# A change to a kernel

A Trainium2 kernel in Tile for eight cores. Each change is traced through the code before it is run; then its result is given, and at the end why.

## The inputs

From the reference program:

~~~python
D_MODEL = 1024
BATCH = 1
SEQ = 512
DEPTH = 2
GRID_W = 64
CTX_LEN = 256
HEAD_DIM = 64
NA_HEADS = 8
NA_WIDTH = NA_HEADS * HEAD_DIM
WIN_R = 8
WIN_C = 16
GQA_Q_HEADS = 8
GQA_KV_HEADS = 2
GQA_GROUP = GQA_Q_HEADS // GQA_KV_HEADS
GQA_WIDTH = GQA_Q_HEADS * HEAD_DIM
GQA_KV_WIDTH = GQA_KV_HEADS * HEAD_DIM
Q_BLOCK = 128
ROPE_THETA = 10000.0
ROT_AXIS = HEAD_DIM // 2
EPS = 1e-6
SPLIT_SIZES = (NA_WIDTH, NA_WIDTH, GQA_KV_WIDTH, GQA_KV_WIDTH,
               NA_WIDTH, GQA_WIDTH, NA_WIDTH, GQA_WIDTH, D_MODEL, D_MODEL)
KV_COLS = 2 * NA_WIDTH + 2 * GQA_KV_WIDTH
IN_COLS = sum(SPLIT_SIZES)
kernel_name = "hybrid_na_gqa_prefix_dit"
_drawn_inputs = setup_float32
def setup_float32(seed: int = 0) -> dict:
    key = jax.random.key(0)
    ks = jax.random.split(key, 16)
    f32 = jnp.float32
    nrm = lambda k, shape, s: jax.random.normal(k, shape, f32) * s
    return {
        "x": nrm(ks[0], (BATCH, SEQ, D_MODEL), 1.0),
        "c": nrm(ks[1], (BATCH, D_MODEL), 1.0),
        "ctx": nrm(ks[2], (BATCH, CTX_LEN, D_MODEL), 1.0),
        "c_ctx": nrm(ks[3], (D_MODEL,), 1.0),
        "w_ada": nrm(ks[4], (DEPTH, D_MODEL, 3 * D_MODEL), D_MODEL ** -0.5),
        "b_ada": nrm(ks[5], (DEPTH, 3 * D_MODEL), 0.02),
        "norm_g": 1.0 + nrm(ks[6], (DEPTH, D_MODEL), 0.05),
        "w_in": nrm(ks[7], (DEPTH, D_MODEL, IN_COLS), D_MODEL ** -0.5),
        "q_norm_a": 1.0 + nrm(ks[8], (DEPTH, HEAD_DIM), 0.05),
        "k_norm_a": 1.0 + nrm(ks[9], (DEPTH, HEAD_DIM), 0.05),
        "q_norm_b": 1.0 + nrm(ks[10], (DEPTH, HEAD_DIM), 0.05),
        "k_norm_b": 1.0 + nrm(ks[11], (DEPTH, HEAD_DIM), 0.05),
        "rpb": nrm(ks[12], (DEPTH, NA_HEADS, 2 * WIN_R - 1, 2 * WIN_C - 1), 0.1),
        "w_o_a": nrm(ks[13], (DEPTH, NA_WIDTH, D_MODEL), NA_WIDTH ** -0.5),
        "w_o_b": nrm(ks[14], (DEPTH, GQA_WIDTH, D_MODEL), GQA_WIDTH ** -0.5),
        "w_out": nrm(ks[15], (DEPTH, D_MODEL, D_MODEL), D_MODEL ** -0.5),
    }
def setup_float32(seed=0):
    import zlib
    import numpy as np
    out = dict(_drawn_inputs(seed))
    spreads = {}
    factors = {'b_ada': 3.645,
     'norm_g': 3.98,
     'q_norm_a': 8.0,
     'k_norm_a': 8.0,
     'q_norm_b': 8.0,
     'k_norm_b': 8.0,
     'rpb': 8.0}
    for name, (base, spread) in spreads.items():
        noise = np.random.default_rng([zlib.crc32(name.encode()), seed]).standard_normal(out[name].shape)
        drawn = base * np.exp(spread * noise) if base else spread * noise
        out[name] = __import__('jax').numpy.asarray(drawn.astype(out[name].dtype))
    for name, factor in factors.items():
        out[name] = (out[name] * factor).astype(out[name].dtype)
    return out
def setup_inputs():
    return {k: jnp.asarray(v).astype(jnp.bfloat16) for k, v in setup_float32(0).items()}
~~~

## The kernel

This version passes the check below. Parts that the changes do not touch are left out, as marked.

~~~python
import numpy as np
import ml_dtypes
import concourse.tile as tile
import concourse.bass as bass
from concourse import mybir
AF = mybir.ActivationFunctionType
OP = mybir.AluOpType
AX = mybir.AxisListType
BF, F32, F32R, F16 = mybir.dt.bfloat16, mybir.dt.float32, mybir.dt.float32r, mybir.dt.float16
ALL = ("core_a", "core_b", "hbm")
G = [list(range(8))]
SL = [(0, 3), (1, 5), (3, 7), (5, 8)]
XL = [(0, 4), (0, 6), (2, 8), (4, 8)]
XO = [0, 4, 10, 16]
NEG = -1e30
LO, HI, FULL = slice(0, 64), slice(64, 128), slice(0, 128)
def input_shard_spec():
    return {
        "ctx": (None, ALL, None),
        "w_ada": (None, None, ALL),
        "b_ada": (None, ALL),
        "rpb": (None, ALL, None, None),
    }
def _tables():
# ... lines 25 to 37 left out
    row = (tok % 64) // 8
    inv = 1.0 / (10000.0 ** (np.arange(16, dtype=np.float32) / 16))
    rope = np.zeros((64, 2, 512), np.float32)
    for a, pos in enumerate((row, col)):
        ang = pos[None, :].astype(np.float32) * inv[:, None].astype(np.float32)
        for h in range(2):
            s = slice(h * 32 + a * 16, h * 32 + a * 16 + 16)
            rope[s, 0] = np.cos(ang)
            rope[s, 1] = np.sin(ang) if h == 0 else -np.sin(ang)
    rope = rope.reshape(64, 2, 8, 2, 32).transpose(0, 1, 3, 2, 4).reshape(64, 2, 2, 256)
    p = np.arange(128)
    kc0 = (p // 64) * 8 + p % 8
    mask = np.full((128, 20, 8), NEG, np.float32)
    for kt in range(4):
        for s in range(*XL[kt]):
            qc = s * 8 + np.arange(8)
            cs = np.clip(qc - 8, 0, 48)
            kc = 16 * kt + kc0
            ok = (kc[:, None] >= cs[None]) & (kc[:, None] < cs[None] + 16)
            mask[:, XO[kt] + s - XL[kt][0], :] = np.where(ok, 0.0, NEG)
    return cst, np.ascontiguousarray(rope), mask.reshape(128, 160).astype(ml_dtypes.bfloat16)
def kernel(tc, ins, outs):
    nc = tc.nc
    v, sc, gp, pe = nc.vector, nc.scalar, nc.gpsimd, nc.tensor
    out = outs[0]
    x, c, ctx, c_ctx = ins["x"], ins["c"], ins["ctx"], ins["c_ctx"]
    w_ada, b_ada, norm_g, w_in = ins["w_ada"], ins["b_ada"], ins["norm_g"], ins["w_in"]
    pid = nc.partition_id()
    cst_np, rope_np, mask_np = _tables()
    cst_d = nc.inline_tensor(cst_np, name="cst_d")
    rope_d = nc.inline_tensor(rope_np, name="rope_d")
    mask_d = nc.inline_tensor(mask_np, name="mask_d")
# ... lines 70 to 82 stand in the diff
        wada = T([128, 2, 8, 384], BF, "wada")
        wsrc = w_ada.rearrange("l (p k) c -> l p k c", p=128)
        cst = T([128, 512], BF, "cst")
        rows = T([32, 128], BF, "rows")
        rows2 = T([4, 128], BF, "rows2")
        xn = T([64, 1024], BF, "xn")
        cn = T([32, 1024], BF, "cn")
        nc.sync.dma_start(out=cv2[:, 0, :], in_=c[0, :].rearrange("(p k) -> p k", p=128))
        nc.scalar.dma_start(out=cv2[:, 1, :], in_=c_ctx[:].rearrange("(p k) -> p k", p=128))
        nc.sync.dma_start(out=wada[:, 0, 0:4], in_=wsrc[0, :, 0:4])
        nc.sync.dma_start(out=wada[:, 0, 4:8], in_=wsrc[0, :, 4:8])
        warm_ = T([128, 512], F16, "pt0")
        v.memset(warm_[:], 0.0)
        v.memset(rows[:], 0.0)
        nc.scalar.dma_start(out=rows[16:22, :], in_=b_ada[:, :].flatten().rearrange("(r p) -> r p", p=128))
# ... lines 98 to 110 stand in the diff
        WOUT = T([128, 8, 1024], BF, "WOUT")
        COLS = {"k": [(0, 1, 64), (1024, 4, 64)], "q": [(1280, 1, 64), (1792, 1, 64)],
                "v": [(512, 1, 64), (1152, 4, 64)], "z": [(2304, 1, 64), (2816, 1, 64)],
                "g": [(3328, 1, 128), (4352, 1, 128)]}
        def load_win(l, names):
            for nm in names:
                for i, (base, div, n) in enumerate(COLS[nm]):
                    off = (pid // div if div > 1 else pid) * n + base
                    nc.sync.dma_start(out=WC[nm][:, :, i * n:i * n + n],
                                      in_=w_in[l, :, bass.ds(off, n)].rearrange("(k p) c -> p k c", p=128))
        def conv(nm, e):
            if nm in "kq":
                e.tensor_copy(WF[nm][:, :, 0:64], WC[nm][:, :, 0:64])
                for h in range(2):
                    e.tensor_copy(WF[nm][:, :, 64 + 32 * h:96 + 32 * h].rearrange("p k (a j) -> p k a j", a=2),
                                  WC[nm][:, :, 64:128].rearrange("p k (a h j) -> p k h a j", a=2, h=2)[:, :, h])
            else:
                e.tensor_copy(WF[nm][:], WC[nm][:])
        def load_wo(l):
            for i in range(2):
# ... lines 131 to 140 stand in the diff
        def load_tb(l):
            for g2 in range(2):
                nc.sync.dma_start(out=TB[l][g2 * 64:g2 * 64 + 64].rearrange("p a b -> p (a b)"),
                                  in_=bass.AP(escr, (l * 16 + g2 * 8) * 480, [[32, 8], [480, 8], [1, 256]]))
        cf = T([128, 128], F32R, "cf")
        eps = T([128, 1], F32, "eps")
        vec = T([128, 32], F32, "vec")
        qkv = T([128, 4], F32, "qkv")
        XT = T([128, 8, 96], F32, "XT")
        XG = T([128, 8, 96], F32, "XG")
        c35 = T([128, 1], F32, "c35")
        QA, KA, QB, KB = (T([128, 768], F32R, n) for n in ("QA", "KA", "QB", "KB"))
        VA = T([128, 6, 128], F16, "VA")
        VB = T([128, 6, 128], F16, "VB")
        BIAS = T([128, 20, 8, 8], BF, "BIAS")
        MOD = [T([128, 8, 6], F32, f"MOD{l}") for l in range(2)]
        HF = [T([128, 8 * n, 8], F32R, f"HF{n}") for n in (64, 32)]
        AT = [T([128, 8, 96], F16, f"AT{l}") for l in range(2)]
        TG = [T([128, 8, 2, 96], F16, f"TG{l}") for l in range(2)]
        OUT_ = T([128, 8, 512], BF, "OUT")
        OUT = [OUT_[64 * i:64 * i + 64] for i in range(2)]
# ... lines 162 to 174 stand in the diff
        mbc = T([128, 4], BF, "mbc")
        vt = T([128, 768], F16, "vt")
# ... lines 177 to 182 stand in the diff
        t1 = [t[:] for t in sg]
        m1 = [T([128, 4, 96], F16, f"m1{i}") for i in range(2)]
        m2 = [T([128, 4, 96], F16, f"m2{i}") for i in range(2)]
        mg = T([128, 8, 96], F16, "mg")
        xf = T([128, 8, 64], BF, "xf")
        xo = T([128, 512], BF, "xo")
        cs_ = T([128, 2, 8], F32, "cs_")
        ce = T([128, 2, 8], F32, "ce")
        chl = T([128, 4, 8], F16, "chl")
        v.memset(eps[:], 1e-6)
# ... lines 193 to 199 stand in the diff
        v.tensor_copy(chl[:, 0:2], cs_[:])
# ... lines 201 to 218 stand in the diff
            def bcast(dst, src, **kw):
                s = next(sems)
                inc = cc.remote_dma_broadcast_einops(dst, src, remote_sem=s, **kw)
# ... lines 222 to 228 stand in the diff
                                  start=(k == 0), stop=(k == 7))
                mm = T([128, 3, 4], F32, f"mm{l}")
                my = T([128, 3, 2], F32, f"my{l}")
                v.tensor_copy(mm[:], mp)
                v.tensor_tensor(out=my[:], in0=mm[:, :, 0:2], in1=mm[:, :, 2:4], op=OP.add)
                v.tensor_tensor(out=my[:], in0=my[:], in1=vec[:, 16 + 3 * l:19 + 3 * l].unsqueeze(2).to_broadcast([128, 3, 2]), op=OP.add)
                bcast(MOD[l][:], my[:].rearrange("p a b -> p (a b)"), repeat="R p f -> S p R f")
            def mod_use(l):
                md = MOD[l][:].rearrange("p r (b q) -> p (r b) q", q=2)
                gs = T([128, 8, 2], F32, f"gs{l}")
                v.scalar_tensor_tensor(gs[:], md[:, 8:16], 1.0, vec[:, 8 * l:8 * l + 8].unsqueeze(2).to_broadcast([128, 8, 2]), op0=OP.add, op1=OP.mult)
# ... lines 240 to 268 stand in the diff
            def scale_x(l, bs, q):
                s, n = (slice(64, 96), 32) if q else (slice(0, 64), 64)
# ... lines 271 to 277 stand in the diff
                sc.activation(rs[:], rs[:], AF.Exp, scale=-0.5)
                bc = lambda t, q, n: t[:, :, q:q + 1].to_broadcast([128, 8, n])
                if l == 0:
                    mod_use(0)
                    scale_x(0, slice(0, 8), 1)
                    scale_x(0, slice(0, 8), 0)
                sh = mods[l][0]
                for q, t0, s in ((1, 0, slice(64, 96)), (0, 0, slice(0, 32)), (0, 32, slice(32, 64))):
                    d = hf[q][:, t0:t0 + 32].rearrange("p t b -> p b t")
                    v.tensor_tensor(out=ht[:, :, s], in0=XG[:, :, s], in1=rs[:, s].unsqueeze(1).to_broadcast([128, 8, 32]), op=OP.mult)
                    v.tensor_tensor(out=d, in0=ht[:, :, s], in1=bc(sh, q, 32), op=OP.add)
                bcast(hv[1].rearrange("p R t b -> p R (t b)"), hf[1][:].rearrange("p t b -> p (t b)"), repeat="R p f -> S p R f")
                for i in range(2):
                    ts = slice(32 * i, 32 * i + 32)
                    bcast(hv[0][:, :, ts].rearrange("p R t b -> p R (t b)"), hf[0][:, ts].rearrange("p t b -> p (t b)"), repeat="R p f -> S p R f")
                warm(20 if l else 14, on1024, sq[:].rearrange("p b t -> p (b t)")[:, 0:512])
            def bias_tables(l):
                for kt in range(4):
                    s0, s1 = SL[kt]
                    o = XO[kt] + s0 - XL[kt][0]
                    n = s1 - s0
                    hi = 32 - (s0 - (2 * kt - 1)) * 8
# ... lines 300 to 321 stand in the diff
                rc = lambda k: HF[1][:, :, k]
# ... lines 323 to 363 stand in the diff
                def sig_a(ps, e):
                    sc.activation(e, ps, AF.Relu, bias=c35[:])
                def sig_b(e):
                    sc.activation(e, e, AF.Exp, scale=-1.0, bias=c35[:])
# ... lines 368 to 563 stand in the diff
                            pe.matmul(oo[b // 4][i][:, b % 4, 0:n], lhsT=WO[r, h, b * 128:b * 128 + 128], rhs=AT[l][r, h, 0:n], start=(h == 0), stop=(h == 7))
                    if b % 4 == 3:
                        i = b // 4
                        bs = slice(4 * i, 4 * i + 4)
# ... lines 568 to 583 stand in the diff
                        v.scalar_tensor_tensor(XT[:, b, s], ot[:, s], gt[:, b, q:q + 1], XT[:, b, s], op0=OP.mult, op1=OP.add)
                    if l == 0:
                        sc.activation(sq[:, b], XT[:, b], AF.Square)
                        if b % 4 == 3:
                            for q in range(2):
                                scale_x(1, slice(b - 3, b + 1), q)
                    else:
# ... lines 591 to 606 stand in the diff
                (nc.sync if r % 2 else nc.scalar).dma_start(out=ov[r], in_=OUT[i][r * 8:r * 8 + 8])
~~~

## The check

Each version is built for the chip and then run in the instruction-level simulator with its race detector on. The run must end, and the outputs must be finite and agree with the reference within bounds. A version can fail by a data race, a semaphore race, a deadlock, NaN or inf, wrong values, a read of memory that it has not written, or a refusal by the build. The simulator fills memory that was never written with NaN and refuses most reads of bytes that still belong to an earlier tile. Tile gives a tile its slot at its first write; tiles of one tag take their slots in the order in which the code first writes them, while other ready work may be reordered; a deadlock over slots is found when the kernel is built.

## Change 1, to the kernel above

~~~diff
--- before.py
+++ after.py
@@ -70,13 +70,12 @@
     zero_d = nc.inline_tensor(np.zeros((2, 512), ml_dtypes.bfloat16), name="zero_d")
     rscr = nc.dram_tensor("rscr", (2, 512), BF, kind="Internal")
     escr = nc.dram_tensor("escr", (2, 16, 15, 32), BF, kind="Internal")
-    with tc.sbuf_pool(name="sb", bufs=1) as sb, tc.psum_pool(name="psA", bufs=1) as psA, \
-            tc.psum_pool(name="psB", bufs=4) as psB, tc.manual_schedule():
+    with tc.sbuf_pool(name="sb", bufs=1) as sb, tc.psum_pool(name="ps", bufs=1) as psp, \
+            tc.manual_schedule():
         sc.preload_act_table_set("natural_log_exp_and_others")
-        def wide(tag):
-            return psA.tile([128, 1024], F32, name=tag)
-        def bank():
-            return psB.tile([128, 512], F32, name="B")
+        PS = psp.tile([128, 4096], F32, name="PS")
+        def B(i):
+            return PS[:, 512 * i:512 * i + 512]
         def T(shape, dt, name):
             return sb.tile(shape, dt, name=name)
         cv2 = T([128, 2, 8], BF, "cv2")
@@ -98,13 +97,6 @@
         nc.scalar.dma_start(out=rows[0:16, :], in_=norm_g[:, :].flatten().rearrange("(r p) -> r p", p=128))
         nc.scalar.dma_start(out=cst[:], in_=cst_d[:, :])
         nc.sync.dma_start(out=xn[:], in_=x[0].rearrange("(r c) d -> r c d", c=64)[:, bass.ds(pid * 8, 8), :])
-        def late_loads():
-            nc.scalar.dma_start(out=cn[:], in_=ctx[0])
-            nc.scalar.dma_start(out=rscr[:, :], in_=zero_d[:, :])
-            nc.scalar.dma_start(out=rscr[:, 8:473], in_=ins["rpb"][:, 0].rearrange("l a b -> l (a b)"))
-            for r0, nm in ((0, "q_norm_"), (2, "k_norm_")):
-                for i in range(2):
-                    nc.scalar.dma_start(out=rows2[r0:r0 + 2, 64 * i:64 * i + 64], in_=ins[nm + "ab"[i]][:, :])
         WC = {n: T([128, 8, w], BF, "WC" + n) for n, w in (("k", 128), ("q", 128), ("v", 128), ("z", 128), ("g", 256))}
         WF = {n: T([128, 8, w], F32R, "WF" + n) for n, w in (("k", 128), ("q", 128), ("v", 128), ("z", 128), ("g", 256))}
         WO = T([128, 8, 1024], BF, "WO")
@@ -131,10 +123,16 @@
                 hs = slice(4 * i, 4 * i + 4)
                 nc.sync.dma_start(out=WO[0:64, hs], in_=ins["w_o_a"][l].rearrange("(h p) c -> p h c", p=64)[:, hs])
                 nc.sync.dma_start(out=WO[64:128, hs], in_=ins["w_o_b"][l].rearrange("(h p) c -> p h c", p=64)[:, hs])
+        def load_wout(l):
             for i in range(4):
                 hs = slice(2 * i, 2 * i + 2)
                 nc.sync.dma_start(out=WOUT[:, hs], in_=ins["w_out"][l].rearrange("(k p) c -> p k c", p=128)[:, hs])
+        nc.sync.dma_start(out=cn[:], in_=ctx[0])
         load_win(0, "kq")
+        for r0, nm in ((0, "q_norm_"), (2, "k_norm_")):
+            for i in range(2):
+                nc.sync.dma_start(out=rows2[r0:r0 + 2, 64 * i:64 * i + 64], in_=ins[nm + "ab"[i]][:, :])
+        nc.sync.dma_start(out=rscr[:, :], in_=zero_d[:, :])
         rope = T([128, 2, 2, 256], F32, "rope")
         mask = T([128, 20, 8], BF, "mask")
         TB = [T([128, 8, 32], BF, f"TB{l}") for l in range(2)]
@@ -162,13 +160,14 @@
         hv = [HF[q][:].rearrange("p (R t) b -> p R t b", R=8) for q in range(2)]
         ident, on1024, bd64 = cst[:, 0:128], cst[:, 128:256], cf[:]
         zt = T([128, 768], F32, "zt")
+        fill = T([128, 2, 768], F32, "fill")
+        rt = T([128, 2, 2, 512], F32, "rt")
         sq = T([128, 8, 96], BF, "sq")
         rs = T([128, 96], F32, "rs")
         ht = zt[:].rearrange("p (b t) -> p b t", b=8)
         hf = [T([128, n, 8], F32R, f"hf{n}") for n in (64, 32)]
         sqk = [T([128, 512], F32R, f"sqk{i}") for i in range(2)]
         rq = [T([128, 512], F32, f"rq{i}") for i in range(2)]
-        nb = [T([128, 512], F32, f"nb{i}") for i in range(2)]
         pt = [warm_] + [T([128, 512], F16, f"pt{i}") for i in range(1, 6)]
         mm_ = T([128, 4], F32, "mm_")
         ma, mb, mc = (T([128, 4], BF, n) for n in ("ma", "mb", "mc"))
@@ -177,6 +176,7 @@
         sz = T([128, 768], F32, "sz")
         lnd = T([128, 768], F32, "lnd")
         t2 = [lnd[:, 0:512], zt[:, 0:512]]
+        gb = T([128, 512], F16, "gb")
         att = T([128, 768], F16, "att")
         tg = [T([128, 8, 2, n], F16, f"tg{n}") for n in (64, 32)]
         sg = [T([128, 512], F32, f"sg{i}") for i in range(2)]
@@ -193,7 +193,6 @@
         v.memset(c35[:], 35.0)
         v.tensor_scalar(cs_[:], cv2[:], -1.0, 80.0, op0=OP.mult, op1=OP.min)
         sc.activation(ce[:], cs_[:], AF.Exp)
-        late_loads()
         v.tensor_scalar(ce[:], ce[:], 1.0, None, op0=OP.add)
         v.reciprocal(ce[:], ce[:])
         v.tensor_tensor(out=cs_[:], in0=cv2[:], in1=ce[:], op=OP.mult)
@@ -201,18 +200,19 @@
         v.tensor_tensor(out=chl[:, 2:4], in0=cs_[:], in1=chl[:, 0:2], op=OP.subtract)
         v.tensor_copy(cf[:], cst[:, 256:384])
         def warm(n, lhsT, rhs):
-            w = bank()
+            w = B(3)
             for i in range(n):
                 pe.matmul(w[:, 0:rhs.free_size()], lhsT=lhsT, rhs=rhs, start=True, stop=True)
         warm(11, warm_[:, 0:128], warm_[:])
-        gp.memset(zt[:], 0.0)
-        for t, s in ((QA, HI), (QB, LO), (KA, HI), (KB, LO)):
-            gp.tensor_copy(t[s, :], zt[s, :])
-        gp.memset(VA[:], 1.0)
-        gp.memset(VB[:], 1.0)
-        gp.memset(zt[:], 1.0)
-        gp.tensor_copy(KA[64:65, :], zt[64:65, :])
-        gp.tensor_copy(KB[0:1, :], zt[0:1, :])
+        def fill_const():
+            gp.memset(VA[:], 1.0)
+            gp.memset(VB[:], 1.0)
+            gp.memset(fill[:, 0, :], 0.0)
+            gp.memset(fill[:, 1, :], 1.0)
+            for t, s in ((QA, HI), (QB, LO), (KA, HI), (KB, LO)):
+                gp.tensor_copy(t[s, :], fill[s, 0, :])
+            gp.tensor_copy(KA[64:65, :], fill[64:65, 1, :])
+            gp.tensor_copy(KB[0:1, :], fill[0:1, 1, :])
         shared = [t[:] for t in MOD + HF + AT + TG + [OUT_]]
         with tc.collective(replica_groups=G, shared_outs=shared, sems=20) as cc:
             sems = iter(cc.sems)
@@ -222,7 +222,7 @@
                 cc.wait_inc(s, inc, acquire=[dst])
             mods = {}
             def mod_part(l):
-                mp = bank()[:, 0:12].rearrange("p (b q) -> p b q", b=3)
+                mp = B(1)[:, 0:12].rearrange("p (b q) -> p b q", b=3)
                 for b in range(3):
                     for k in range(8):
                         pe.matmul(mp[:, b], lhsT=wada[:, l, k, b * 128:b * 128 + 128], rhs=chl[:, :, k],
@@ -240,29 +240,29 @@
                 gth = T([128, 8, 2], F32, f"gth{l}")
                 v.tensor_scalar(gth[:], md[:, 16:24], 0.5, None, op0=OP.mult)
                 mods[l] = (md[:, 0:8], gs, gth)
-            vps = bank()
+            vps = B(4)
             pe.matmul(vps[:, 0:32], lhsT=rows[:], rhs=ident[0:32, 0:32], start=True, stop=True)
             v.tensor_copy(vec[:], vps[:, 0:32])
             mod_part(0)
             nc.sync.dma_start(out=rope[64:128], in_=rope_d[:, :, :, :])
+            nc.sync.dma_start(out=rscr[:, 8:473], in_=ins["rpb"][:, 0].rearrange("l a b -> l (a b)"))
+            load_win(0, "vz")
             nc.sync.dma_start(out=mask[:], in_=mask_d[:, :].rearrange("p (s c) -> p s c", c=8))
-            load_win(0, "vz")
-            conv("k", gp)
-            conv("q", gp)
+            for l in range(2):
+                nc.sync.dma_start(out=escr[l], in_=bass.AP(rscr, l * 512, [[1, 16], [31, 15], [1, 32]]))
+            load_tb(0)
             qb_ = T([128, 4], BF, "qb_")
-            xps = wide("OA")[:].rearrange("p (b t) -> p b t", b=8)
+            xps = PS[:, 2048:3072].rearrange("p (b t) -> p b t", b=8)
             for b in range(8):
                 pe.matmul(xps[:, b, 0:64], lhsT=xn[:, b * 128:b * 128 + 128], rhs=ident[0:64, 0:64], start=True, stop=True)
                 pe.matmul(xps[:, b, 64:96], lhsT=cn[:, b * 128:b * 128 + 128], rhs=ident[0:32, 0:32], start=True, stop=True)
             sc.activation(sq[:], xps[:, :, 0:96], AF.Square)
             v.tensor_copy(XT[:], xps[:, :, 0:96])
-            for l in range(2):
-                nc.scalar.dma_start(out=escr[l], in_=bass.AP(rscr, l * 512, [[1, 16], [31, 15], [1, 32]]))
             def make_qkv():
-                pr = bank()
+                pr = B(6)
                 pe.matmul(pr[:, 0:4], lhsT=rows2[:], rhs=ident[0:4, 0:4], start=True, stop=True)
                 v.tensor_copy(qb_[:], pr[:, 0:4])
-                pr2 = bank()
+                pr2 = B(7)
                 pe.matmul(pr2[:, 0:4], lhsT=cst[:, 384:512], rhs=qb_[:], start=True, stop=True)
                 v.tensor_scalar(qkv[:, 0:2], pr2[:, 0:2], 0.125, None, op0=OP.mult)
                 v.tensor_copy(qkv[:, 2:4], pr2[:, 2:4])
@@ -271,7 +271,7 @@
                 gs = mods[l][1]
                 v.tensor_tensor(out=XG[:, bs, s], in0=XT[:, bs, s], in1=gs[:, bs, q:q + 1].to_broadcast([128, bs.stop - bs.start, n]), op=OP.mult)
             def norm_h(l):
-                ms = bank()
+                ms = B(1)
                 for k in range(8):
                     pe.matmul(ms[:, 0:96], lhsT=on1024, rhs=sq[:, k], start=(k == 0), stop=(k == 7))
                 sc.activation(rs[:], ms[:, 0:96], AF.Ln, bias=eps[:])
@@ -300,22 +300,30 @@
                     src = TB[l][:, ::-1, hi - 8 * n:hi][:, :, ::-1].rearrange("p r (s c) -> p s r c", c=8)
                     gp.tensor_tensor(out=BIAS[:, o:o + n], in0=src,
                                      in1=mask[:, o:o + n].unsqueeze(2).to_broadcast([128, n, 8, 8]), op=OP.add)
-            conv("v", gp)
             for l in range(2):
                 cq = l == 0
                 xc = lambda t: t[:, 0:512].rearrange("p (R t) -> p R t", R=8)
                 if l == 0:
+                    conv("k", gp)
+                    conv("q", gp)
                     norm_h(0)
+                    conv("v", gp)
+                    conv("z", gp)
+                    fill_const()
+                    gp.memset(BIAS[:], NEG)
+                    bias_tables(0)
                     make_qkv()
-                    conv("z", gp)
-                    load_tb(0)
                     sc.activation(WC["g"][0:1, 0, 0:1], HF[1][0:1, 0, 0:1].bitcast(F32), AF.Copy)
                     load_win(0, "g")
                     nc.sync.dma_start(out=wada[:, 1], in_=wsrc[1])
+                    load_wo(0)
+                    load_win(1, "kqvz")
+                    load_wout(0)
                     load_tb(1)
-                    load_wo(0)
-                    gp.memset(BIAS[:], NEG)
-                    bias_tables(0)
+                    load_win(1, "g")
+                for a in range(2):
+                    for j, gi in ((0, 2 + l), (1, l)):
+                        v.tensor_scalar(rt[HI, a, j].rearrange("p (i t) -> p i t", i=2), rope[HI, a], qkv[HI, gi:gi + 1], None, op0=OP.mult)
                 def px(dst, nm, rhs, off=0):
                     for k in range(8):
                         pe.matmul(dst, lhsT=WF[nm][:, k, off:off + 128], rhs=rhs(k), start=(k == 0), stop=(k == 7))
@@ -323,41 +331,35 @@
                 rx = lambda i: (lambda k: hv[0][:, :, 32 * i:32 * i + 32, k])
                 rfull = lambda k: HF[0][:, :, k]
                 xi = lambda t, i: t.rearrange("p (R t) -> p R t", R=8)
-                def kq_bank(rhs, q):
-                    ps = bank()
+                def kq(ps, rhs, q):
                     px(ps[:, 0:256], "k", rhs)
                     if q:
                         px(ps[:, 256:512], "q", rhs)
-                    return ps
-                def chain1(ps, n, i):
+                def sumsq(n, i):
+                    pe.matmul(B(5)[:, 0:n], lhsT=bd64, rhs=sqk[i % 2][:, 0:n], start=True, stop=True)
+                    sc.activation(rq[i % 2][:, 0:n], B(5)[:, 0:n], AF.Ln, bias=eps[:])
+                    sc.activation(rq[i % 2][:, 0:n], rq[i % 2][:, 0:n], AF.Exp, scale=-0.5)
+                def square(ps, n, i):
                     sc.activation(sqk[i % 2][:, 0:n], ps[:, 0:n], AF.Square)
-                    ss = bank()
-                    pe.matmul(ss[:, 0:n], lhsT=bd64, rhs=sqk[i % 2][:, 0:n], start=True, stop=True)
-                    sc.activation(rq[i % 2][:, 0:n], ss[:, 0:n], AF.Ln, bias=eps[:])
-                    sc.activation(rq[i % 2][:, 0:n], rq[i % 2][:, 0:n], AF.Exp, scale=-0.5)
                 KQ = ((KA, KB, 2 + l, slice(0, 256)), (QA, QB, l, slice(256, 512)))
                 def scale(dst, ps, r, cols, gi, part):
                     v.scalar_tensor_tensor(dst, ps[part, cols], qkv[part, gi:gi + 1], r[part, cols], op0=OP.mult, op1=OP.mult)
+                r8 = lambda t: t.rearrange("p (R t) -> p R t", R=8)
                 def scale3(dst, ps, r, cols, gi, part):
-                    v3 = lambda t: t.rearrange("p (R t) -> p R t", R=8)
-                    v.scalar_tensor_tensor(dst, v3(ps[part, cols]), qkv[part, gi:gi + 1], v3(r[part, cols]), op0=OP.mult, op1=OP.mult)
+                    v.scalar_tensor_tensor(dst, r8(ps[part, cols]), qkv[part, gi:gi + 1], r8(r[part, cols]), op0=OP.mult, op1=OP.mult)
                 def chunk(t, i, part):
                     return t[part, 0:512].rearrange("p (R h t) -> p R h t", R=8, h=2)[:, :, i, :]
-                def rope_b(i, ps, r):
-                    for j, (TA, TB_, gi, cols) in enumerate(KQ):
-                        scale(nb[i][HI, cols], ps, r, cols, gi, HI)
-                    n2 = nb[i][:].rearrange("p (a t) -> p a t", a=2)
-                    cos = lambda s: rope[s, 0, i].unsqueeze(1).to_broadcast([s.stop - s.start, 2, 256])
-                    sin = lambda s: rope[s, 1, i].unsqueeze(1).to_broadcast([s.stop - s.start, 2, 256])
+                def rope_b(i, ps):
                     o2 = lambda t: t.rearrange("p (a t) -> p a t", a=2)
                     a, b = slice(64, 96), slice(96, 128)
-                    gp.tensor_tensor(out=o2(t2[i])[a], in0=n2[b], in1=sin(b), op=OP.mult)
-                    v.tensor_tensor(out=o2(t2[i])[b], in0=n2[a], in1=sin(a), op=OP.mult)
-                    gp.tensor_tensor(out=o2(t1[i])[HI], in0=n2[HI], in1=cos(HI), op=OP.mult)
-                def rope_add(i):
+                    tb = lambda f, s: rt[s, f, :, 256 * i:256 * i + 256]
+                    v.tensor_tensor(out=o2(t1[i][HI]), in0=o2(ps[HI]), in1=tb(0, HI), op=OP.mult)
+                    v.tensor_tensor(out=o2(t2[i][a]), in0=o2(ps[b]), in1=tb(1, b), op=OP.mult)
+                    v.tensor_tensor(out=o2(t2[i][b]), in0=o2(ps[a]), in1=tb(1, a), op=OP.mult)
+                    gp.tensor_tensor(out=t1[i][HI], in0=t1[i][HI], in1=t2[i][HI], op=OP.add)
+                def rope_s(i, r):
                     for TA, TB_, gi, cols in KQ:
-                        v3 = lambda t: t[HI, cols].rearrange("p (R t) -> p R t", R=8)
-                        (v if i else gp).tensor_tensor(out=chunk(TB_, i, HI), in0=v3(t1[i]), in1=v3(t2[i]), op=OP.add)
+                        gp.tensor_tensor(out=chunk(TB_, i, HI), in0=r8(t1[i][HI, cols]), in1=r8(r[HI, cols]), op=OP.mult)
                 def pieces(nm, out_, rhs, off, ks):
                     for k in ks:
                         pe.matmul(out_, lhsT=WF[nm][:, k, off:off + 128], rhs=rhs(k), start=(k == 0), stop=(k == 7))
@@ -368,196 +370,217 @@
                     sc.activation(e, e, AF.Ln, bias=1.0)
                 def sig_c(dst, e):
                     sc.activation(dst, e, AF.Exp, scale=-1.0)
-                def mrow(TQ, srow, cols, cm, mr=None):
-                    mr = bank()
-                    n = len(cm)
+                def mrow(b, row, cm, e=None):
+                    mr = B(b)
                     for t, m in enumerate(cm):
                         pe.matmul(mr[0:1, t * 128:t * 128 + 128], lhsT=m, rhs=ident, start=True, stop=True)
-                    sc.activation(TQ[srow:srow + 1, cols], mr[0:1, 0:n * 128], AF.Copy, scale=-1.0)
-                def max_a(qt):
-                    ps = bank()
+                def max_a(qt, b):
+                    ps = B(b)
                     ks = range(max(0, 2 * qt - 1), min(8, 2 * qt + 3))
                     n = len(ks) * 64
                     q = QA[0:64, qt * 128:qt * 128 + 128]
+                    pe.matmul(ps[:, n:n + 256], lhsT=q, rhs=KA[0:64, 512:768], start=True, stop=True)
                     pe.matmul(ps[:, 0:n], lhsT=q, rhs=KA[0:64, ks[0] * 64:ks[0] * 64 + n], start=True, stop=False)
                     for i, s in enumerate(ks):
                         kt, half = s // 2, s % 2
                         o = XO[kt] + 2 * qt - XL[kt][0]
                         pe.matmul(ps[:, i * 64:i * 64 + 64], lhsT=BIAS[:, o:o + 2].rearrange("p a b c -> p (a b c)"),
                                   rhs=ident[:, half * 64:half * 64 + 64], start=False, stop=(i == len(ks) - 1))
-                    pe.matmul(ps[:, n:n + 256], lhsT=q, rhs=KA[0:64, 512:768], start=True, stop=True)
                     v.reduce_max(ma[:, qt:qt + 1], ps[:, 0:n + 256], axis=AX.X)
-                def probs(i, TQ, TK, kt, q0, q1, bias):
-                    st = bank()
+                def max_b(t, b, pc_):
+                    q = QB[64:128, t * 128:t * 128 + 128]
+                    pe.matmul(pc_, lhsT=q, rhs=KB[64:128, 512:768], start=True, stop=True)
+                    pe.matmul(B(b), lhsT=q, rhs=KB[64:128, 0:512], start=True, stop=True)
+                    v.reduce_max(mb[:, t:t + 1], B(b), axis=AX.X)
+                def max_bc(t, ps):
+                    v.reduce_max(mbc[:, t:t + 2], ps.rearrange("p (t k) -> p t k", t=2), axis=AX.X)
+                def max_c(i, TQ, TK, part, b):
+                    for t in range(2):
+                        pe.matmul(B(b)[:, 256 * t:256 * t + 256], lhsT=TQ[part, 512 + t * 128:640 + t * 128], rhs=TK[part, 512:768], start=True, stop=True)
+                def max_cr(i, b):
+                    v.reduce_max(mc[:, 2 * i:2 * i + 2], B(b).rearrange("p (t k) -> p t k", t=2), axis=AX.X)
+                def probs(i, b, TQ, TK, kt, q0, q1, bias):
+                    st = B(b)
                     n = q1 - q0
                     if bias is not None:
                         pe.matmul(st[:, 0:n], lhsT=ident, rhs=bias, start=True, stop=False)
                     pe.matmul(st[:, 0:n], lhsT=TK[:, kt * 128:kt * 128 + 128], rhs=TQ[:, q0:q1], start=(bias is None), stop=True)
                     sc.activation(pt[i][:, 0:n], st[:, 0:n], AF.Exp)
                 KTS = (4, 5, 0, 1, 2, 3)
-                def pa(i):
+                def pa(i, b):
                     kt = KTS[i]
                     if kt < 4:
                         s0, s1 = SL[kt]
                         o = XO[kt] + s0 - XL[kt][0]
-                        probs(i, QA, KA, kt, s0 * 64, s1 * 64, BIAS[:, o:o + s1 - s0].rearrange("p a b c -> p (a b c)"))
+                        probs(i, b, QA, KA, kt, s0 * 64, s1 * 64, BIAS[:, o:o + s1 - s0].rearrange("p a b c -> p (a b c)"))
                     else:
-                        probs(i, QA, KA, kt, 0, 512, None)
+                        probs(i, b, QA, KA, kt, 0, 512, None)
                 def pva(i):
                     kt = KTS[i]
                     s0, s1 = SL[kt] if kt < 4 else (0, 8)
                     pe.matmul(oa[:, s0 * 64:s1 * 64], lhsT=VA[:, kt], rhs=pt[i][:, 0:(s1 - s0) * 64], start=(i == 0), stop=(i == 5))
-                def pb(i):
-                    probs(i, QB, KB, KTS[i], 0, 512, None)
+                def pb(i, b):
+                    probs(i, b, QB, KB, KTS[i], 0, 512, None)
                 def pvb(i):
                     pe.matmul(ob[:, 0:512], lhsT=VB[:, KTS[i]], rhs=pt[i][:], start=(i == 0), stop=(i == 5))
-                def post_a(o_, num, den, cols):
-                    sc.activation(lnd[num, cols], o_[den, cols], AF.Ln)
+                def inv(o_, num, den, cols):
+                    sc.activation(lnd[num, cols], o_[den], AF.Ln)
                     sc.activation(lnd[num, cols], lnd[num, cols], AF.Exp, scale=-1.0)
-                def post_b(o_, num, den, cols):
-                    v.tensor_tensor(out=lnd[num, cols], in0=lnd[num, cols], in1=sz[num, cols], op=OP.mult)
-                    v.tensor_tensor(out=att[num, cols], in0=lnd[num, cols], in1=o_[num, cols], op=OP.mult)
-                def max_b(t, pc_):
-                    ps = bank()
-                    q = QB[64:128, t * 128:t * 128 + 128]
-                    pe.matmul(ps[:], lhsT=q, rhs=KB[64:128, 0:512], start=True, stop=True)
-                    pe.matmul(pc_[:, 256 * (t % 2):256 * (t % 2) + 256], lhsT=q, rhs=KB[64:128, 512:768], start=True, stop=True)
-                    v.reduce_max(mb[:, t:t + 1], ps[:], axis=AX.X)
-                    if t % 2:
-                        v.reduce_max(mbc[:, t - 1:t + 1], pc_[:].rearrange("p (t k) -> p t k", t=2), axis=AX.X)
-                def max_c(i, TQ, TK, part):
-                    ps = bank()
-                    for t in range(2):
-                        pe.matmul(ps[:, 256 * t:256 * t + 256], lhsT=TQ[part, 512 + t * 128:640 + t * 128], rhs=TK[part, 512:768], start=True, stop=True)
-                    return lambda: v.reduce_max(mc[:, 2 * i:2 * i + 2], ps[:].rearrange("p (t k) -> p t k", t=2), axis=AX.X)
+                def gate(o_, num, cols):
+                    v.tensor_tensor(out=sz[num, cols], in0=sz[num, cols], in1=o_[num], op=OP.mult)
+                def post(num, cols):
+                    v.tensor_tensor(out=att[num, cols], in0=lnd[num, cols], in1=sz[num, cols], op=OP.mult)
                 nz = 768 if cq else 512
                 X, XC = slice(0, 512), slice(512, 768)
-                pc = kq_bank(rc, cq)
-                vt_ = wide("OA")[:, 0:768]
-                px(vt_[:, XC], "v", rc)
-                chain1(pc, 512 if cq else 256, 0)
-                px0 = kq_bank(rx(0), True)
+                pc, p0, p1 = B(4), B(6), B(7)
+                nc_ = 512 if cq else 256
+                vt_, zw = PS[:, 0:768], PS[:, 1024:1792]
+                kq(pc, rc, cq)
+                square(pc, nc_, 0)
+                pieces("v", vt_[:, XC], rc, 0, range(0, 6))
+                sumsq(nc_, 0)
+                pieces("v", vt_[:, XC], rc, 0, range(6, 8))
+                kq(p0, rx(0), True)
+                square(p0, 512, 1)
                 for TA, TB_, gi, cols in KQ[:2 if cq else 1]:
                     scale(TA[LO, XC], pc, rq[0], cols, gi, LO)
                     scale(TB_[HI, XC], pc, rq[0], cols, gi, HI)
-                zw = wide("OB")
-                if cq:
-                    px(zw[:, XC], "z", rc)
-                chain1(px0, 512, 1)
-                px1 = kq_bank(rx(1), True)
-                rope_b(0, px0, rq[1])
+                if cq:
+                    pieces("z", zw[:, XC], rc, 0, range(0, 5))
+                sumsq(512, 1)
+                rope_b(0, p0)
+                kq(p1, rx(1), True)
+                square(p1, 512, 0)
                 for TA, TB_, gi, cols in KQ:
-                    scale3(chunk(TA, 0, LO), px0, rq[1], cols, gi, LO)
-                rope_add(0)
-                pieces("v", vt_[:, X], rfull, 0, range(0, 4))
-                chain1(px1, 512, 0)
-                if cq:
-                    max_c(0, QA, KA, LO)()
-                pieces("v", vt_[:, X], rfull, 0, range(4, 6))
-                if cq:
-                    max_c(1, QB, KB, HI)()
-                pieces("v", vt_[:, X], rfull, 0, range(6, 8))
-                pieces("z", zw[:, X], rfull, 0, range(0, 8))
+                    scale3(chunk(TA, 0, LO), p0, rq[1], cols, gi, LO)
+                rope_s(0, rq[1])
+                if cq:
+                    pieces("z", zw[:, XC], rc, 0, range(5, 8))
+                pieces("z", zw[:, X], rfull, 0, range(0, 1 if cq else 2))
+                sumsq(512, 0)
+                rope_b(1, p1)
+                pieces("z", zw[:, X], rfull, 0, range(1 if cq else 2, 8))
                 for TA, TB_, gi, cols in KQ:
-                    scale3(chunk(TA, 1, LO), px1, rq[0], cols, gi, LO)
-                rope_b(1, px1, rq[0])
-                sc.activation(vt[:], vt_, AF.Copy)
+                    scale3(chunk(TA, 1, LO), p1, rq[0], cols, gi, LO)
+                rope_s(1, rq[0])
+                zr = XG[:].rearrange("p b t -> p (b t)")
+                sig_a(zw[:, 0:nz], zr[:, 0:nz])
+                sc.activation(sz[:, 0:nz], zr[:, 0:nz], AF.Exp, scale=-1.0, bias=c35[:])
                 if l == 0:
                     conv("g", gp)
-                zr = XG[:].rearrange("p b t -> p (b t)")
-                sig_a(zw[:, 0:nz], zr[:, 0:nz])
-                for t in range(4):
-                    max_a(t)
-                sc.activation(sz[:, 0:nz], zr[:, 0:nz], AF.Exp, scale=-1.0, bias=c35[:])
-                vp = wide("OA")[:, 0:768].rearrange("p (t c) -> p t c", t=6)
+                pieces("v", vt_[:, X], rfull, 0, range(0, 4))
+                max_a(0, 4)
+                pieces("v", vt_[:, X], rfull, 0, range(4, 6))
+                max_a(1, 5)
+                pieces("v", vt_[:, X], rfull, 0, range(6, 8))
+                max_a(2, 6)
+                sc.activation(vt[:], vt_, AF.Copy)
+                max_a(3, 7)
+                max_b(0, 4, B(2)[:, 0:256])
+                vp = vt_.rearrange("p (t c) -> p t c", t=6)
                 for t in range(6):
                     pe.matmul(vp[:, t], lhsT=vt[:, t * 128:t * 128 + 128], rhs=ident, start=True, stop=True)
-                rope_add(1)
+                mrow(3, QA[64:65, X], [ma[:, t:t + 1] for t in range(4)])
+                sc.activation(QA[64:65, X], B(3)[0:1, :], AF.Copy, scale=-1.0)
+                max_b(1, 5, B(2)[:, 256:512])
+                max_bc(0, B(2))
                 sc.activation(VA[:, :, 0:64], vp[:, :, 0:64], AF.Copy)
+                pa(0, 6)
                 sc.activation(VB[:, :, 64:128], vp[:, :, 64:128], AF.Copy)
-                mrow(QA, 64, X, [ma[:, t:t + 1] for t in range(4)])
-                pc01 = bank()
-                max_b(0, pc01)
-                pa(0)
-                max_b(1, pc01)
-                pa(1)
+                pa(1, 7)
+                oa, ob, oc = B(0), B(2), B(1)
+                max_b(2, 4, B(3)[:, 0:256])
+                pva(0)
+                pa(2, 6)
+                max_b(3, 5, B(3)[:, 256:512])
+                max_bc(2, B(3))
+                v.tensor_tensor(out=mb[:], in0=mb[:], in1=mbc[:], op=OP.max)
+                pva(1)
+                pa(3, 7)
+                pva(2)
+                pa(4, 4)
+                pva(3)
+                pa(5, 6)
+                pva(4)
+                if cq:
+                    max_c(0, QA, KA, LO, 2)
+                    max_cr(0, 2)
+                pva(5)
+                mrow(5, None, [mb[:, t:t + 1] for t in range(4)])
+                v.tensor_scalar(QB[0:1, X], B(5)[0:1, :], -1.0, None, op0=OP.mult)
                 sc.activation(sz[:, 0:nz], sz[:, 0:nz], AF.Ln, bias=1.0)
-                oa = wide("OA")[:, 0:768]
-                ob = wide("OB")[:, 0:768]
-                pva(0)
-                pc23 = bank()
-                max_b(2, pc23)
-                pa(2)
-                pva(1)
-                max_b(3, pc23)
-                pa(3)
-                pva(2)
-                v.tensor_tensor(out=mb[:], in0=mb[:], in1=mbc[:], op=OP.max)
-                pa(4)
-                pva(3)
-                pa(5)
-                sig_c(sz[:, 0:nz], sz[:, 0:nz])
+                sc.activation(sz[:, 0:nz], sz[:, 0:nz], AF.Exp, scale=-1.0)
                 gp.tensor_scalar(zr[:, 0:nz], zr[:, 0:nz], -35.0, None, op0=OP.add)
                 gp.tensor_tensor(out=sz[:, 0:nz], in0=sz[:, 0:nz], in1=zr[:, 0:nz], op=OP.mult)
-                pva(4)
-                pva(5)
-                if cq:
-                    mr = bank()
-                    for t in range(4):
-                        pe.matmul(mr[0:1, t * 128:t * 128 + 128], lhsT=mc[:, t:t + 1], rhs=ident, start=True, stop=True)
-                    sc.activation(QA[64:65, XC], mr[0:1, 0:256], AF.Copy, scale=-1.0)
-                    sc.activation(QB[0:1, XC], mr[0:1, 256:512], AF.Copy, scale=-1.0)
+                if cq:
+                    max_c(1, QB, KB, HI, 7)
+                    max_cr(1, 7)
+                pieces("g", B(3), rfull, 0, range(0, 2))
+                pb(0, 4)
+                pb(1, 6)
+                pb(2, 5)
+                if cq:
+                    mrow(1, None, [mc[:, t:t + 1] for t in range(4)])
+                pvb(0)
+                pb(3, 7)
+                if cq:
+                    v.tensor_scalar(QA[64:65, XC], B(1)[0:1, 0:256], -1.0, None, op0=OP.mult)
+                    v.tensor_scalar(QB[0:1, XC], B(1)[0:1, 256:512], -1.0, None, op0=OP.mult)
+                v.reciprocal(lnd[LO, X], oa[HI])
+                pvb(1)
+                pb(4, 4)
+                pvb(2)
+                pb(5, 6)
+                pvb(3)
+                if cq:
                     ptc = [T([128, 512], F16, f"ptc{i}") for i in range(2)]
-                    for i in range(2):
-                        st = bank()
+                    for i, b in ((0, 5), (1, 7)):
+                        st = B(b)
                         for j, (TQ, TK) in enumerate(((QA, KA), (QB, KB))):
                             pe.matmul(st[:, 256 * j:256 * j + 256], lhsT=TK[:, 512 + i * 128:640 + i * 128], rhs=TQ[:, XC], start=True, stop=True)
-                        sc.activation(ptc[i][:], st[:], AF.Exp)
-                mr = bank()
-                for t in range(4):
-                    pe.matmul(mr[0:1, t * 128:t * 128 + 128], lhsT=mb[:, t:t + 1], rhs=ident, start=True, stop=True)
-                v.tensor_scalar(QB[0:1, X], mr[0:1, :], -1.0, None, op0=OP.mult)
-                if cq:
-                    for j, (V_, o_) in enumerate(((VA, oa), (VB, ob))):
+                pvb(4)
+                pvb(5)
+                if cq:
+                    sc.activation(ptc[0][:], B(5), AF.Exp)
+                inv(ob, HI, LO, X)
+                if cq:
+                    sc.activation(ptc[1][:], B(7), AF.Exp)
+                    for j, V_ in enumerate((VA, VB)):
                         for i in range(2):
-                            pe.matmul(o_[:, XC], lhsT=V_[:, 4 + i], rhs=ptc[i][:, 256 * j:256 * j + 256], start=(i == 0), stop=(i == 1))
-                v.reciprocal(lnd[LO, X], oa[HI, X])
-                pb(0)
-                pb(1)
-                pb(2)
-                for i in range(6):
-                    if i + 3 < 6:
-                        pb(i + 3)
-                    pvb(i)
-                gp.tensor_tensor(out=lnd[LO, X], in0=lnd[LO, X], in1=sz[LO, X], op=OP.mult)
-                v.tensor_tensor(out=att[LO, X], in0=lnd[LO, X], in1=oa[LO, X], op=OP.mult)
-                post_a(ob, HI, LO, X)
-                post_b(ob, HI, LO, X)
+                            pe.matmul(oc[:, 256 * j:256 * j + 256], lhsT=V_[:, 4 + i], rhs=ptc[i][:, 256 * j:256 * j + 256], start=(i == 0), stop=(i == 1))
+                gate(oa, LO, X)
+                gate(ob, HI, X)
+                post(LO, X)
+                post(HI, X)
                 bcast(AT[l][:, :, 0:64], att[:, X].rearrange("p (s f) -> p s f", s=8), rearrange="R p S f -> S p R f")
                 if cq:
-                    post_a(oa, LO, HI, XC)
-                    post_a(ob, HI, LO, XC)
-                    post_b(oa, LO, HI, XC)
-                    post_b(ob, HI, LO, XC)
+                    inv(oc[:, 0:256], LO, HI, XC)
+                    inv(oc[:, 256:512], HI, LO, XC)
+                    gate(oc[:, 0:256], LO, XC)
+                    gate(oc[:, 256:512], HI, XC)
+                    post(LO, XC)
+                    post(HI, XC)
                     bcast(AT[l][:, :, 64:96], att[:, XC].rearrange("p (s f) -> p s f", s=8), rearrange="R p S f -> S p R f")
                 v3 = lambda t: t.rearrange("p (s f) -> p s f", s=8)
-                for j in range(2):
-                    g_ = bank()
-                    px(g_[:], "g", rfull, 128 * j)
-                    sc.activation(tg[0][:, :, j, :], v3(g_[:]), AF.Tanh, scale=0.5)
+                pieces("g", B(3), rfull, 0, range(2, 8))
+                sc.activation(tg[0][:, :, 0, :], v3(B(3)), AF.Tanh, scale=0.5)
+                px(B(4), "g", rfull, 128)
+                sc.activation(tg[0][:, :, 1, :], v3(B(4)), AF.Tanh, scale=0.5)
                 bcast(TG[l][:, :, :, 0:64], tg[0][:], rearrange="R p S j f -> S p R j f")
                 if cq:
-                    g_ = bank()
                     for j in range(2):
-                        px(g_[:, 256 * j:256 * j + 256], "g", rc, 128 * j)
-                    sc.activation(tg[1][:].rearrange("p s j f -> p j s f"), g_[:].rearrange("p (j s f) -> p j s f", j=2, s=8), AF.Tanh, scale=0.5)
+                        px(B(6)[:, 256 * j:256 * j + 256], "g", rc, 128 * j)
+                    sc.activation(tg[1][:].rearrange("p s j f -> p j s f"), B(6).rearrange("p (j s f) -> p j s f", j=2, s=8), AF.Tanh, scale=0.5)
                     bcast(TG[l][:, :, :, 64:96], tg[1][:], rearrange="R p S j f -> S p R j f")
                 sc.preload_act_table_set("natural_log_exp_and_others")
                 if l == 0:
                     mod_part(1)
+                    for nm in "kqvz":
+                        conv(nm, gp)
                     bias_tables(1)
+                    conv("g", gp)
                 n = 96 if cq else 64
-                oo = [[bank()[:].rearrange("p (b t) -> p b t", b=4) for i in range(2)] for hf_ in range(2)]
+                oo = [[B(b).rearrange("p (b t) -> p b t", b=4) for b in bs] for bs in ((5, 7), (4, 6))]
                 for b in range(8):
                     for h in range(8):
                         for i, r in ((0, LO), (1, HI)):
@@ -568,16 +591,11 @@
                         v.scalar_tensor_tensor(m1[i][:, :, 0:n], TG[l][:, bs, 0, 0:n], 1.0, oo[i][0][:, :, 0:n], op0=OP.add, op1=OP.mult)
                         v.scalar_tensor_tensor(m2[i][:, :, 0:n], TG[l][:, bs, 1, 0:n], 1.0, oo[i][1][:, :, 0:n], op0=OP.add, op1=OP.mult)
                         v.tensor_tensor(out=mg[:, bs, 0:n], in0=m1[i][:, :, 0:n], in1=m2[i][:, :, 0:n], op=OP.add)
-                if l == 0:
-                    gp.tensor_copy(WC["k"][0:1, 0, 0:1], AT[0][0:1, 0, 0:1])
-                    load_win(1, "kqvzg")
-                    for nm in "kqvz":
-                        conv(nm, gp)
                 gt = mods[l][2]
                 if l == 0:
                     mod_use(1)
                 for b in range(8):
-                    ot = (bank() if 2 <= b < 6 else wide("OAOB"[b % 2 * 2:b % 2 * 2 + 2]))[:, 0:n]
+                    ot = B((0, 1, 2, 3, 5, 7, 4, 6)[b])[:, 0:n]
                     for k in range(8):
                         pe.matmul(ot, lhsT=WOUT[:, k, b * 128:b * 128 + 128], rhs=mg[:, k, 0:n], start=(k == 0), stop=(k == 7))
                     for q, s in ((0, slice(0, 64)), (1, slice(64, 96)))[:2 if cq else 1]:
@@ -591,16 +609,16 @@
                         sc.activation(xf[:, b], XT[:, b, 0:64], AF.Copy)
                         if b % 4 == 3:
                             i = b // 4
-                            fp = bank()
+                            fp = B(i)
                             for j in range(4):
                                 pe.matmul(fp[64 * i:64 * i + 64, j * 128:j * 128 + 128], lhsT=xf[:, 4 * i + j], rhs=ident, start=True, stop=True)
                             v.tensor_copy(xo[64 * i:64 * i + 64], fp[64 * i:64 * i + 64, :])
                             bcast(OUT[i], xo[64 * i:64 * i + 64], repeat="R p f -> S p R f")
                 if l == 0:
                     norm_h(1)
-                    conv("g", gp)
-                    sc.activation(WO[0:1, 0, 0:1], HF[0][0:1, 511, 0:1].bitcast(F32), AF.Copy)
+                    gp.tensor_copy(WO[0:1, 0, 0:1], HF[0][0:1, 511, 0:1].bitcast(F32))
                     load_wo(1)
+                    load_wout(1)
         for i in range(2):
             ov = out[0, :, 512 * i:512 * i + 512].rearrange("(r s c) d -> r c s d", r=8, s=8)
             for r in range(8):
~~~

### Trace

1. The hunks in order.
   - Pools: `wide` and `bank` (psA, psB) give way to one tile `PS` [128, 4096] F32, with bank `B(i)` at columns 512i to 512i+511.
   - Loads: `late_loads` goes. `cn`, `rows2` and `rscr` move to the sync queue, and `load_wout` is split out of `load_wo`.
   - Tiles: `fill` [128,2,768] F32, `rt` [128,2,2,512] F32 and `gb` [128,512] F16 come in. `nb` (two [128,512] F32) goes.
   - `fill_const` replaces the early memsets through `zt`.
   - `mod_part`, `norm_h` and `make_qkv` use fixed banks. `rscr`, `escr` and `load_tb(0)` are moved.
   - Layer 0 start: converts are reordered, the layer-1 loads `load_win(1, "kqvz")` and `load_win(1, "g")` move to the front, and `rt` is built.
   - Rope reads PSUM and `rt`. Maxima, probabilities, context attention and gates go to numbered banks. Layer-1 converts move ahead of the output product, and the old late `load_win(1, "kqvzg")` goes.

2. PSUM size. 4096 × 4 = 16384 bytes per partition, which is all eight banks of 2 KiB. No other PSUM pool is left, so it fits exactly.

3. SBUF size. Does the growth fit? Every `T(...)` line is printed or in the diff, so the passing kernel can be totalled, in bytes per partition with small tiles padded to 32.
   - cv2 32, wada 12288, cst 1024, rows and rows2 512, xn and cn 4096, pt0 to pt5 6144: 24096.
   - WC 12288, WF 24576, WO and WOUT 32768: 93728.
   - rope 4096, mask 320, TB 1024, cf 512, eps/vec/qkv/c35 224, XT and XG 6144: 106048.
   - QA, KA, QB, KB 12288, VA and VB 3072, BIAS 2560, MOD 384: 124352.
   - HF 24576, AT 3072, TG 6144, OUT 8192: 166336.
   - zt 3072, sq 1536, rs 384, hf 3072, sqk 4096, rq 4096, nb 4096: 186688.
   - mm_, ma, mb, mc, mbc 160, vt 1536, sz 3072, lnd 3072, att 1536, tg 3072, sg 4096: 203232.
   - m1 and m2 3072, mg 1536, xf and xo 2048, cs_/ce/chl 192, mod tiles and qb_ 480, ptc 2048: 212608.

4. The limit. The Trainium skill's SBUF page gives 224 KiB active less 16 KiB descriptor scratch, about 208 KiB usable, which is 212992 bytes. The passing total of 212608 is 384 bytes under it, so the old kernel agrees with that limit. The change adds fill 6144 + rt 8192 + gb 1024 − nb 4096 = 11264, giving 223872. Leaving out `gb`, which no line writes and which may therefore never get a slot, and `mm_` likewise, the total is still 222816. That is 9824 bytes over 212992.

5. Can slots be shared to bring that down? The pool is `tc.sbuf_pool(name="sb", bufs=1)`, and `name=name` gives each tile its own tag, so each holds its own slot. `fill` could only save space by taking the tag of `zt`, and it does not. The sum stands against the stated limit. Were the 16 KiB scratch not reserved, the bound would be 229376 and the total would fit; the code shows no line that releases it.

6. Layer-1 gate weights. `load_win(0, "g")` writes `WC["g"]`. In the same `if l == 0` block, `load_wo(0)`, `load_win(1, "kqvz")`, `load_wout(0)` and `load_tb(1)` follow, then `load_win(1, "g")` writes `WC["g"]` again. Who reads the layer-0 bytes between? The converts before these loads are "k", "q", "v" and "z". The first `conv("g", gp)` stands after `sc.activation(sz[:, 0:nz], zr[:, 0:nz], AF.Exp, ...)`, later in program order. It therefore copies layer-1 columns into `WF["g"]`, and the layer-0 pieces `pieces("g", B(3), rfull, 0, ...)` and `px(B(4), "g", rfull, 128)` use the wrong layer's gates. The write-write and write-read orders are tracked, so this is no race: it is finite and wrong.

7. The other early loads. `load_win(1, "kqvz")` comes after conv k, q, v and z of layer 0, so those reads precede it. The second converts follow the last layer-0 products with `WF`. `load_wout(0)` and `load_wo(0)` are first loads; the layer-1 ones follow all layer-0 uses. These close.

8. `max_a` order. The context block `ps[:, n:n + 256]` is now first, with start and stop set. Then the window group starts in the same bank and clears its bits, while the Trainium skill's PSUM page says data stays. With t = 0, ks is 0 to 2 and n = 192; with t = 1, ks is 1 to 4 and n = 256, ending at column 512. Nothing adds to the context block afterwards. Closed.

9. The split accumulation in `B(3)`. Pieces 0 to 1 of "g" open a group; pieces 2 to 7 come after the context block. Banks used between are 4, 6, 5, 7, 1, 2 and 0: `pb`, `mrow(1, ...)`, `oc` = B(1), `ob` = B(2), `oa` = B(0). None starts a group in bank 3. The `max_bc(2, B(3))` read precedes the opening write. Closed. The `z` group at columns 1024 to 1791 spans bank 2 and half of bank 3; `pieces("z", zw[:, XC], ...)` lies in bank 3 alone, and the 512-wide one in bank 2 alone.

10. New operands. In `rope_b`, VectorE reads one PSUM input and one SBUF input starting at the same partition. The new gpsimd adds and products read `t1`, `t2` and `r`, and the copies in `fill_const` read `fill`, all SBUF. `rt[HI]` is written from `rope[HI]` and `qkv` after `make_qkv`, ahead of any read. `fill` is memset before its copies. These close.

11. Small DRAM moves. `rscr` is zeroed, then columns 8:473 are written, then `escr` reads it, then `load_tb(0)` reads `escr`, in that program order. The tracked dependencies cover them as before.

12. Weighing. Two faults remain. The space total is met first, at the build, on every schedule, by 9824 bytes or more if the usable size is 208 KiB, a limit that the old total respects by 384 bytes. If the builder grants more, the layer-0 gates from layer-1 weights give wrong values on every run. The forecast is a build refusal for lack of SBUF, with wrong values as the alternative.

Verdict before the run: the build refuses it (chance of passing: 4 in 100).

### Result

The version was refused by the build.

~~~text
ValueError: Not enough space for pool "sb" with 218.625 kb per partition, max_allocated=0 in MemoryType.SB. There was 207.8740234375 kb per partition left
Pool allocated at kernel.py:82
~~~

## Trying a fix

Steps 3 to 5 found the space fault: pool "sb" asks 218.625 kb, the 223872 bytes counted there with `gb`, against 207.874 kb, about 212863, so 11009 bytes must go. Step 6 found the second fault, at `load_win(1, "g")`. Tiles idle at the time can lend the space, keeping `rt` and `fill_const`.

~~~diff
--- before.py
+++ after.py
@@ -161,5 +161,4 @@
         ident, on1024, bd64 = cst[:, 0:128], cst[:, 128:256], cf[:]
         zt = T([128, 768], F32, "zt")
-        fill = T([128, 2, 768], F32, "fill")
         rt = T([128, 2, 2, 512], F32, "rt")
         sq = T([128, 8, 96], BF, "sq")
@@ -177,11 +176,10 @@
         lnd = T([128, 768], F32, "lnd")
         t2 = [lnd[:, 0:512], zt[:, 0:512]]
-        gb = T([128, 512], F16, "gb")
         att = T([128, 768], F16, "att")
         tg = [T([128, 8, 2, n], F16, f"tg{n}") for n in (64, 32)]
         sg = [T([128, 512], F32, f"sg{i}") for i in range(2)]
         t1 = [t[:] for t in sg]
-        m1 = [T([128, 4, 96], F16, f"m1{i}") for i in range(2)]
-        m2 = [T([128, 4, 96], F16, f"m2{i}") for i in range(2)]
+        m1 = [pt[1 + i][:, 0:384].rearrange("p (b t) -> p b t", b=4) for i in range(2)]
+        m2 = [pt[3 + i][:, 0:384].rearrange("p (b t) -> p b t", b=4) for i in range(2)]
         mg = T([128, 8, 96], F16, "mg")
         xf = T([128, 8, 64], BF, "xf")
@@ -208,10 +206,10 @@
             gp.memset(VA[:], 1.0)
             gp.memset(VB[:], 1.0)
-            gp.memset(fill[:, 0, :], 0.0)
-            gp.memset(fill[:, 1, :], 1.0)
+            gp.memset(sz[:], 0.0)
+            gp.memset(lnd[:], 1.0)
             for t, s in ((QA, HI), (QB, LO), (KA, HI), (KB, LO)):
-                gp.tensor_copy(t[s, :], fill[s, 0, :])
-            gp.tensor_copy(KA[64:65, :], fill[64:65, 1, :])
-            gp.tensor_copy(KB[0:1, :], fill[0:1, 1, :])
+                gp.tensor_copy(t[s, :], sz[s, :])
+            gp.tensor_copy(KA[64:65, :], lnd[64:65, :])
+            gp.tensor_copy(KB[0:1, :], lnd[0:1, :])
         shared = [t[:] for t in MOD + HF + AT + TG + [OUT_]]
         with tc.collective(replica_groups=G, shared_outs=shared, sems=20) as cc:
@@ -321,5 +319,4 @@
                     load_wout(0)
                     load_tb(1)
-                    load_win(1, "g")
                 for a in range(2):
                     for j, gi in ((0, 2 + l), (1, l)):
@@ -469,4 +466,5 @@
                 if l == 0:
                     conv("g", gp)
+                    load_win(1, "g")
                 pieces("v", vt_[:, X], rfull, 0, range(0, 4))
                 max_a(0, 4)
@@ -534,5 +532,5 @@
                 pvb(3)
                 if cq:
-                    ptc = [T([128, 512], F16, f"ptc{i}") for i in range(2)]
+                    ptc = [tg[0][:].rearrange("p s j f -> p (s j f)")[:, 512 * i:512 * i + 512] for i in range(2)]
                     for i, b in ((0, 5), (1, 7)):
                         st = B(b)
~~~

Dropping `fill` (6144), `gb` (1024), `m1` and `m2` (3072) and `ptc` (2048) leaves 211584 bytes, 1279 under the limit. Each lender is idle over its loan, and tracked accesses order the later rewrite. Layer 0 now converts its own gate weights before the layer-1 load. The risks are a view of `tg[0]` or `pt` that the build refuses, and a fault in the many fixed banks that the space error hid; a pass is likelier than not. Chance of passing: 69 in 100.

The patched version passed the check.

The run confirms that the tiles fit pool "sb" and that the lent tiles give right values in the simulator; the patched version was not run on a chip. The patch cures the fault and keeps `rt` and the fixed banks. It gives up the early `load_win(1, "g")` and some freedom of overlap, as the writes of `rope_b(0)` to `lnd` now wait for its memset and for the copy out of its partition 64. No run tested the moved load or any single loan alone.

## Why change 1 failed

The rule that decides it: without `offset=`, each distinct tag (here each tile name) in a `bufs=1` pool holds its own slot as long as the pool is open, so sizes add, and a declared tile counts even if no line writes it. The space left comes from the message; the Trainium skill's SBUF page gives about 208 KiB, 129 bytes more. Before the change the pool fitted with only 255 bytes to spare.

On a chip. The build refuses this version, so no program exists and nothing reaches a chip.

The trace in hindsight. Steps 3 and 4 decided it: their total with `gb` is the one that the build reports.

Step 4 takes 212992 bytes as the usable size, which is 129 too many: the message leaves 212863, so the real margin was 255 and not the 384 that steps 4 and 12 give. Step 4 also says that `gb` "may therefore never get a slot", and `mm_` likewise: the reported total includes their 1024 and 32 bytes. With those and the 129 bytes, the true excess is 11009, not 9824.

The result settles the doubt in step 5 about the scratch: the message leaves the pool less than 208 KiB, as it would with the scratch reserved. Step 5 is false in "could only save space by taking the tag of `zt`": the patched version saves all of `fill` by using `sz` and `lnd` as the sources.

Step 6's second fault, `load_win(1, "g")` ahead of the layer-0 `conv("g", gp)`, follows from the code, but no run showed it. The patched version puts that load after the convert.

To carry over. When a change adds tiles to a `bufs=1` SBUF pool, add up every tag (here every tile name) in bytes, unwritten ones too, and compare the sum with the space left, which can be slightly under 208 KiB.
